# A change to a kernel

A Trainium2 kernel in Tile. Each change is traced through the code before it is run; then its result is given, and at the end why.

## The inputs

From the reference program:

~~~python
D_MODEL = 1024
BATCH = 1
SEQ = 256
DEPTH = 2
N_MIXERS = 2
N_MLA_LAYERS = (DEPTH + 1) // 2
N_SB_LAYERS = DEPTH // 2
BLOCK_Q = 128
EPS = 1e-6
MLA_HEADS = 8
MLA_Q_LORA = 384
MLA_KV_LORA = 256
MLA_NOPE = 128
MLA_ROPE = 64
MLA_V = 128
ROPE_THETA = 10000.0
POS_OFFSET_MAX = 4096
SB_HEADS = 8
SB_HEAD_DIM = D_MODEL // SB_HEADS
MEM_LEN = 256
MEM_HEADS = 4
MEM_HEAD_DIM = 128
D_FF = 4 * D_MODEL
NEG_BIG = -1e30
N_A_LAYERS = DEPTH // 2
N_B_LAYERS = DEPTH - N_A_LAYERS
ALPHA = (2.0 * DEPTH) ** 0.25
BETA = (8.0 * DEPTH) ** -0.25
LN_EPS = 1e-5
NEG_INF = -1e30
RET_HEADS = 4
RET_QK_DIM = D_MODEL // RET_HEADS
RET_V_DIM = 2 * D_MODEL // RET_HEADS
RET_CHUNK = 128
RET_IN = 2 * RET_HEADS * RET_QK_DIM + 2 * RET_HEADS * RET_V_DIM
NSA_HEADS = 16
NSA_GROUPS = 4
NSA_REP = NSA_HEADS // NSA_GROUPS
NSA_HEAD_DIM = D_MODEL // NSA_HEADS
N_BRANCH = 3
CMP_STRIDE = 16
CMP_LEN = 2 * CMP_STRIDE
CMP_HIDDEN = 256
SLC_BLOCK = 64
SLC_TOPK = 16
WINDOW = 512
Q_BLOCK = 128
def setup_inputs(seed=0):
    out = dict(first_inputs(seed))
    for name, value in second_inputs(seed + 1).items():
        if name != "x":
            out[name + "_2"] = value
    return out
def setup_inputs(seed=0):
    import zlib
    import numpy as np
    out = dict(_drawn_inputs(seed))
    spreads = {}
    factors = {'norm_mix': 3.725,
     'norm_cross': 8.0,
     'norm_mem': 7.554,
     'mla_g_q': 8.0,
     'mla_g_kv': 5.909,
     'ada_b_2': 3.32,
     'kv_ada_b_2': 29.213,
     'cmp_pe_2': 8.0,
     'cmp_b1_2': 62.566}
    for name, (base, spread) in spreads.items():
        noise = np.random.default_rng([zlib.crc32(name.encode()), seed]).standard_normal(out[name].shape)
        drawn = base * np.exp(spread * noise) if base else spread * noise
        out[name] = jnp.asarray(drawn.astype(out[name].dtype))
    for name, factor in factors.items():
        out[name] = (out[name] * factor).astype(out[name].dtype)
    return out
~~~

## The kernel

This version passes the check below. Parts that the changes do not touch are left out, as marked.

~~~python
import math
from contextlib import ExitStack
import numpy as np
import concourse.bass as bass
from concourse import mybir
F32 = mybir.dt.float32
F32R = mybir.dt.float32r
F16 = mybir.dt.float16
I32 = mybir.dt.int32
U32 = mybir.dt.uint32
AF = mybir.ActivationFunctionType
ALU = mybir.AluOpType
AX = mybir.AxisListType
PSUM = bass.MemoryType.PSUM
P = 128
S = 256
D = 1024
KT = D // P
EPS = 1e-6
# ... lines 20 to 22 left out
TWO_PI = 2.0 * math.pi
H_MLA, QL, KVL, ROPE = 8, 384, 256, 64
RET_H, RET_DV = 4, 512
NSA_G, NSA_R, HD, CMP_N = 4, 4, 64, 15
PEER_H, NK, TOPK = 8, 128, 16
PART = 64
# ... lines 29 to 36 stand in the diff
    out = []
    for c in cols:
        t = w[:, c].reshape(k, P, P)
        out.append(t)
    return np.concatenate(out, axis=0)
# ... lines 42 to 48 left out
def _pack_t(w, cols=None, group=0):
    if cols is None:
        cols = [slice(i * P, (i + 1) * P) for i in range(w.shape[1] // P)]
    t = _tiles(w, cols)
    if group:
        k = w.shape[0] // P
        head = t[:group * k].reshape(group, k, P, P).transpose(1, 0, 2, 3).reshape(group * k, P, P)
        t = np.concatenate([head, t[group * k:]], axis=0)
    return _grans(t)
# ... lines 58 to 63 left out
def _consts():
# ... lines 65 to 67 left out
    parts = {}
    parts["ident"] = np.eye(P)
    parts["cmask"] = np.concatenate([tri, np.zeros((P, P)), tri], axis=1)
    parts["tril"] = (i[:, None] >= i[None, :]).astype(f)
    m = i[:, None] % 64 == i[None, :] % 64
# ... lines 73 to 83 stand in the diff
    parts["cok"] = ok.astype(f).transpose(1, 0, 2).reshape(P, 2 * CMP_N)
    cols, arrs, at = {}, [], 0
    for n, a in parts.items():
        cols[n] = (at, at + a.shape[1])
        at += a.shape[1]
        arrs.append(np.asarray(a, dtype=f))
    return np.ascontiguousarray(np.concatenate(arrs, axis=1)), cols
def _ret_tables():
# ... lines 92 to 100 left out
    for h in range(RET_H):
        full = []
        for k0, q0 in ((0, 0), (P, P)):
            k = k0 + np.arange(P)
            d = q[None, q0:] - k[:, None]
            full.append(np.where(d >= 0, np.exp(np.maximum(d, 0) * lg[h]), 0.0) * dk ** -0.5)
# ... lines 107 to 112 stand in the diff
        ("norm_mem", _feat(a["norm_mem"])), ("norm_mlp", _feat(a["norm_mlp"])),
        ("norm_final", _feat(a["norm_final"])), ("g_q", _feat(a["mla_g_q"])),
        ("g_kv", _feat(a["mla_g_kv"])), ("ada_b", _feat(a["ada_b_2"])),
# ... lines 116 to 121 stand in the diff
        VEC[n] = (at, at + v.shape[1])
        at += v.shape[1]
    return np.ascontiguousarray(np.concatenate([v for _, v in parts], axis=1))
def pack(a):
# ... lines 126 to 131 left out
    o["consts"] = _consts()[0]
    o["ret_tab"] = _ret_tables()
    w = a["mla_w_dkv"][0]
# ... lines 135 to 141 stand in the diff
        b = h * (P + ROPE)
        r = b + P
        blocks.append(_tiles(uq, [slice(b, b + P),
# ... lines 145 to 152 left out
    o["sb_qk"] = _pack_t(wq, [slice(s * D + h * P, s * D + (h + 1) * P) for h in range(8) for s in range(2)])
    o["sb_v"] = _pack_v(wq[:, 2 * D:])
# ... lines 155 to 161 stand in the diff
        o[f"mlp_out{i}"] = _pack_t(a["mlp_w_out"][i])
    wr = a["ret_w_in_2"][0]
    o["ret_v"] = _pack_v(wr[:, 2 * D:4 * D])
# ... lines 165 to 168 left out
    kv = a["nsa_w_kv_2"]
# ... lines 170 to 183 left out
        np.stack([w2[0], w2[0], w2[1]], axis=2).transpose(1, 0, 2, 3).reshape(P, 2 * 192))
# ... lines 185 to 191 left out
    ada = np.concatenate([a["ada_w_2"][0].T, a["ada_w_2"][1].T, a["kv_ada_w_2"].T], axis=0)
    o["ada"] = np.ascontiguousarray(ada.reshape(112, P, D))
    return o
# ... lines 195 to 209 stand in the diff
        self.next_conv = 0
# ... lines 211 to 245 stand in the diff
            self.skip()
        if self.col == 0:
            self.conv.pop(self.at - 1, None)
# ... lines 249 to 262 left out
class TileSum:
    def __init__(self, k, ps, n, start=True):
        self.k, self.ps, self.n, self.start = k, ps, n, start
    def square(self, i, src):
        sq = self.k.act.tile([P, S], F32, name="sq", bufs=2)
        self.k.nc.scalar.activation(sq, src, AF.Square)
        self.add(i, sq)
    def add(self, i, x):
        k = self.k
        mm = k.nc.tensor.matmul
        if i == 0:
            self.acc = x
        elif i < self.n - 1:
            prev = self.acc
            if i == 1:
                self.acc = k.act.tile([P, S], F32, name="acc", bufs=2)
# ... lines 279 to 287 stand in the diff
        self.defer = []
        self.bg = []
        self.pool_share = 4
# ... lines 291 to 296 left out
    def drain_bg(self):
        while self.bg:
# ... lines 299 to 307 stand in the diff
        return self.const[:, a:b]
    def v(self, name, i):
        a, b = VEC[name]
        assert a + i < b
        return self.vec[:, a + i:a + i + 1]
    def mm3(self, ps, wh, wl, xh, xl, start, stop):
        mm = self.nc.tensor.matmul
        mm(ps, wh, xh, start=start, stop=False)
        mm(ps, wh, xl, start=False, stop=False)
        mm(ps, wl, xh, start=False, stop=stop)
    def lin_head(self, name, xh, xl, kt, evac, psum, tag, pre=None):
        banks = []
        for j in range(GROUP // 2):
# ... lines 321 to 329 stand in the diff
                kw = dict(skip_group_check=True)
# ... lines 331 to 351 stand in the diff
    def lin_v(self, name, xh, xl, kt, cg, evac):
        mm = self.nc.tensor.matmul
        for g in range(cg):
            pt = []
# ... lines 356 to 362 stand in the diff
                    t = slice(b * P, (b + 1) * P)
                    mm(pt[b], xh[:, i, t], wh, start=i == 0, stop=False)
                    mm(pt[b], xl[:, i, t], wh, start=False, stop=False)
                    mm(pt[b], xh[:, i, t], wl, start=False, stop=i == kt - 1)
            for f in d:
                f()
            for b in range(2):
                evac(g, b, pt[b])
    def split(self, h, l, src, scale=None):
        if scale is None:
            self.nc.scalar.activation(h, src, AF.Copy)
            self.nc.vector.tensor_tensor(l, src, h.bitcast(F32), op=ALU.subtract)
        else:
            self.nc.scalar.activation(h, src, AF.Copy, scale=scale)
            self.nc.vector.scalar_tensor_tensor(l, src, scale, h.bitcast(F32), op0=ALU.mult, op1=ALU.subtract)
    def rstd(self, ps, n, eps, pool, name, width=S, out=None):
        nc = self.nc
        v = pool.tile([P, width], F32, name="meanc", bufs=1)
        nc.vector.tensor_scalar(v, ps, 1.0 / n, eps, op0=ALU.mult, op1=ALU.add)
        return self.rstd_of(v, pool, name, width, out)
    def rstd_of(self, v, pool, name, width=S, out=None):
        nc = self.nc
        y = pool.tile([P, width], F32, name="modt", bufs=2)
        t = pool.tile([P, width], F32, name="modt", bufs=2)
        r = (out or pool).tile([P, width], F32, name=name)
        nc.scalar.activation(y, v, AF.Ln)
        nc.scalar.activation(y, y, AF.Exp, scale=-0.5)
        nc.vector.scalar_tensor_tensor(t, y, -0.5, v, op0=ALU.mult, op1=ALU.mult)
        nc.vector.tensor_mul(t, t, y)
        nc.vector.scalar_tensor_tensor(r, t, 1.5, y, op0=ALU.add, op1=ALU.mult)
        return r
    def setup(self):
        nc, ctx, tc = self.nc, self.ctx, self.tc
        cp = ctx.enter_context(tc.tile_pool(name="const", bufs=1))
        self.cp = cp
        self.stream = ctx.enter_context(tc.tile_pool(name="stream", bufs=1))
        self.xp = ctx.enter_context(tc.tile_pool(name="xres", bufs=1))
        arr, self.ccols = _consts()
# ... lines 401 to 415 stand in the diff
        nc.vector.tensor_copy(self.iota8, self.c("iota").unsqueeze(2).to_broadcast([P, P, 8]))
    def open_ps(self):
# ... lines 418 to 431 stand in the diff
        nc.vector.tensor_scalar(t, t, 12582912.0, None, op0=ALU.add)
        nc.vector.tensor_scalar(t, t, -12582912.0, None, op0=ALU.add)
        c1 = 6.28125
# ... lines 435 to 437 left out
        for cst in (c1, c2, c3):
            nc.vector.scalar_tensor_tensor(ang, t, -cst, ang, op0=ALU.mult, op1=ALU.add)
        nc.vector.tensor_scalar(ang, ang, ph, None, op0=ALU.add)
# ... lines 441 to 451 stand in the diff
                t = pool.tile([P, D], F32, name="adaw", bufs=3)
                nc.sync.dma_start(t, self.a["ada"][j])
                tiles[j] = t
# ... lines 455 to 463 left out
        for c0 in (8, 32, 48 + 8, 48 + 32, 96 + 8):
            nc.vector.tensor_scalar(self.mod[:, c0:c0 + 8], self.mod[:, c0:c0 + 8], 1.0, None, op0=ALU.add)
    def norm_begin(self, gname, gi, kts=KT, tag="x", pool=None, bank="sum"):
        st = {}
# ... lines 468 to 474 stand in the diff
    def norm_tile(self, st, n, src):
        st["sum"].square(n, src)
        self.split(st["h"][:, n, :], st["l"][:, n, :], src, self.v(st["g"], st["gi"] + n))
    def norm_finish(self, st, n, name, out=None):
        self.flush()
        return self.rstd(st["ps"], n, EPS, self.act, name, out=out)
    def resid(self, name, oh, ol, kt, nxt, scale=None):
# ... lines 482 to 487 left out
                t = self.act.tile([P, S], F32, name="modt", bufs=2)
# ... lines 489 to 500 left out
    def soft_causal(self, ps, scale, pool, gate=None, sb=3):
# ... lines 502 to 529 left out
        mm = self.nc.tensor.matmul
# ... lines 531 to 534 left out
    class Pipe:
        def __init__(self, steps, lag):
            self.steps, self.lag, self.q = steps, list(lag) + [0], []
        def push(self, h):
            self.q.append([h, 0, None, 0])
            self.run()
# ... lines 541 to 553 left out
        def gen(self):
            while self.q:
                self.run()
# ... lines 557 to 617 stand in the diff
            mm = nc.tensor.matmul
# ... lines 619 to 631 left out
            pipe = self.Pipe([lambda h, _: scores(*h), lambda h, s: tr(h, s), lambda h, t: out(h[0], t)], (2, 1))
            for h in range(H_MLA):
                dst = []
                for j in range(3):
                    t = mp.tile([P, S], F32, name=f"qk{j}", bufs=2)
                    dst.append(t)
# ... lines 638 to 647 stand in the diff
            pipe.drain()
            self.nxt = self.norm_begin("norm_cross", 0)
            self.resid("mla_o", oh, ol, KT, self.nxt)
    def mem_load(self):
        self.memn = self.mempool.tile([P, KT, S], F32, name="memn")
        self.nc.sync.dma_start(self.memn, self.a["memT"])
    def mem_k(self, i, hook=None):
        nc = self.nc
        mp = self.mempool
        mk = self.memkv.tile([P, 4, S], F32, name="memk", bufs=2)
        if i == 0:
            st = self.norm_begin("norm_mem", 0, pool=mp, tag="m", bank="s")
            self.mk, self.mst, self.mem_r = [mk], [st], None
        else:
            st = {"h": mp.tile([P, KT, S], F32R, name="mh", bufs=1), "l": mp.tile([P, KT, S], F32R, name="ml", bufs=1)}
            self.mk.append(mk)
            self.mst.append(st)
# ... lines 665 to 680 stand in the diff
            self.nc.tensor.transpose(pt[:, j * P:(j + 1) * P], r[:, j * P:(j + 1) * P], self.ident)
            self.nc.vector.tensor_copy(dst[:, j:j + 1], pt[:, j * P:j * P + 1])
    def mem_v(self, i):
        mv = self.memkv.tile([P, 2, 512], F32, name="memv", bufs=2)
        self.mv = getattr(self, "mv", []) + [mv]
        def evac_v(g, b, p):
# ... lines 687 to 690 left out
    def cross(self, i):
        nc, tc = self.nc, self.tc
        st = self.nxt
        rs = self.late(st, D, "rs")
        mm = nc.tensor.matmul
        scale = P ** -0.5
        with tc.tile_pool(name="cross", bufs=1, reuse_waits="tile") as mp:
# ... lines 698 to 724 left out
            def out(h, pT):
# ... lines 726 to 728 left out
                self.split(oh[:, h, :], ol[:, h, :], o)
            pipe = self.Pipe([lambda h, _: scores(*h), lambda h, s: tr(h, s), lambda h, t: out(h[0], t)], (2, 1))
# ... lines 731 to 737 stand in the diff
                self.bg.append(pipe.gen())
                self.mem_k(1)
                self.mem_v(1)
            pipe.drain()
            self.nxt = self.norm_begin("norm_mlp", i * KT)
            self.resid(f"xa_o{i}", oh, ol, 4, self.nxt)
    def mlp(self, i):
        nc, tc = self.nc, self.tc
        st = self.nxt
        rs = self.late(st, D, "rs")
        with tc.tile_pool(name="mlp", bufs=1, reuse_waits="tile") as mp:
# ... lines 749 to 760 left out
            r2 = mp.tile([P, S], F32, name="r2")
# ... lines 762 to 767 left out
    def sb(self):
        nc, tc = self.nc, self.tc
        st = self.nxt
        rs = self.late(st, D, "rs")
        mm = nc.tensor.matmul
        scale = P ** -0.5
        with tc.tile_pool(name="sb", bufs=1, reuse_waits="tile") as mp:
            V = mp.tile([P, 2, D], F32, name="V")
# ... lines 776 to 819 left out
            pipe = self.Pipe([lambda h, _: scores(*h), lambda h, s: sums(h, s), lambda h, t: out(h[0], t)], (2, 1))
            for h in range(8):
                dst = []
                for j in range(2):
                    t = mp.tile([P, S], F32, name=f"qk{j}", bufs=2)
                    dst.append(t)
# ... lines 826 to 832 stand in the diff
            self.resid("sb_o", oh, ol, KT, self.nxt)
    def modcol(self, base, n):
        return self.mod[:, base + n:base + n + 1]
    def modulate(self, h, l, src, sc, sh, n, eng=None):
        t = self.act.tile([P, S], F32, name="modt", bufs=2)
        (eng or self.nc.vector).tensor_scalar(t, src, self.modcol(sc, n), self.modcol(sh, n), op0=ALU.mult, op1=ALU.add)
# ... lines 839 to 841 left out
        st = self.nxt
        r = self.norm_finish(st, D, "rs")
        self.h1 = self.act.tile([P, KT, S], F32R, name="xh", bufs=1), self.act.tile([P, KT, S], F32R, name="xl", bufs=1)
# ... lines 845 to 853 left out
    def ret(self):
        nc, tc = self.nc, self.tc
        mm = nc.tensor.matmul
        xh, xl = self.h1
        with tc.tile_pool(name="ret", bufs=1, reuse_waits="tile") as mp:
# ... lines 859 to 861 left out
            V = mp.tile([P, 2, 2048], F32, name="V")
            on = mp.tile([P, 16, S], F32, name="on")
# ... lines 864 to 883 left out
                pss = self.ps.tile([P, S], F32, name="sum", bufs=1)
# ... lines 885 to 887 left out
                    sq = self.act.tile([P, S], F32, name="sq", bufs=2)
# ... lines 889 to 898 left out
            for h in range(RET_H):
# ... lines 900 to 902 left out
                def evac(n, p):
# ... lines 904 to 912 left out
                    nc.vector.tensor_tensor(dst[:, 0, :], dst[:, 0, :], t1, op=ALU.subtract)
                    nc.vector.tensor_mul(dst[:, 1, :], x1, sin)
# ... lines 915 to 928 stand in the diff
# ... lines 929 to 934 left out
        g0, b0 = VEC["ln_g"][0], VEC["ln_b"][0]
# ... lines 936 to 943 left out
        for i, c0 in enumerate((g0, b0)):
# ... lines 945 to 958 left out
        mean = self.act.tile([P, S], F32, name="mean", bufs=1)
        m2 = self.act.tile([P, S], F32, name="meanc", bufs=1)
# ... lines 961 to 963 left out
        nc.vector.tensor_tensor(m2, mean, mean, op=ALU.mult)
# ... lines 965 to 968 left out
        ps = self.ps.tile([P, 2, S], F32, name="sum", bufs=1)
# ... lines 970 to 979 left out
        t = self.act.tile([P, S], F32, name="modt", bufs=2)
# ... lines 981 to 998 left out
    def peer(self, layer):
        nc, tc = self.nc, self.tc
        mm = nc.tensor.matmul
        es = ExitStack()
        hh = self.act.tile([P, KT, S], F32R, name="xh", bufs=1)
        hl = self.act.tile([P, KT, S], F32R, name="xl", bufs=1)
# ... lines 1005 to 1020 left out
        tp = tk.enter_context(tc.tile_pool(name="topk", bufs=1, reuse_waits="tile"))
# ... lines 1022 to 1038 left out
        def evac_q(n, p):
            q = tp.tile([P, S], F32, name="q", bufs=2)
            nc.scalar.copy(q, p)
            def score():
# ... lines 1043 to 1049 left out
                if n % 4 == 3:
                    for b in range(2):
                        s = tp.tile([P, 4, NK], F32, name=f"sc{b}", bufs=3)
                        nc.scalar.copy(s.rearrange("p a b -> p (a b)"), spt[b])
# ... lines 1054 to 1060 stand in the diff
                t = tp.tile(shape, dt, name=f"{name}{b}", bufs=1)
                r.append(t)
            return r
        def route():
            done = 0
# ... lines 1066 to 1141 left out
        share, self.pool_share = self.pool_share, 2
# ... lines 1143 to 1145 left out
        def u_chunks(c0, c1, dst, per=None):
# ... lines 1147 to 1225 left out
        self.pool_share = 1
# ... lines 1227 to 1229 left out
        self.pool_share = share
        v_chunks(G0, LATE, True, False)
        u_chunks(PART + EARLY, 2 * PART, G0)
        self.pool_share = 1
# ... lines 1234 to 1236 left out
        self.pool_share = share
# ... lines 1238 to 1240 left out
        ps = pw.tile([P, 2, S], F32, name="w")
# ... lines 1242 to 1246 left out
    def nsa(self):
        nc, tc = self.nc, self.tc
        mm = nc.tensor.matmul
        with ExitStack() as es:
# ... lines 1251 to 1253 left out
            h1 = self.act.tile([P, KT, S], F32R, name="xh", bufs=1), self.act.tile([P, KT, S], F32R, name="xl", bufs=1)
# ... lines 1255 to 1276 left out
            kc = mp.tile([P, 2, 2, CMP_N], F32, name="kc")
# ... lines 1278 to 1293 left out
            def evac_k(n, p):
                if n < 4:
                    nc.scalar.copy(nat[:, n, :], p)
                    def sw(n=n):
# ... lines 1298 to 1304 stand in the diff
                        nc.scalar.copy(kT[r, (n - 4) // 2, n % 2, e, :], p[r])
            self.lin_head("nsa_k", kh, kl, KT, evac_k, self.ps, "lin")
            self.lin_t("nsa_k", kh, kl, KT, 8, evac_k, first=GROUP)
            def evac_v(g, b, p):
# ... lines 1309 to 1312 left out
            pg = self.ps.tile([P, 2, 256], F32, name="lin")
# ... lines 1314 to 1353 left out
                s = mp.tile([P, 2, 2, CMP_N], F32, name="cs", bufs=3)
# ... lines 1355 to 1414 left out
            def evac_q(n, p):
                q = mp.tile([P, S], F32, name="q", bufs=3)
                nc.scalar.activation(q, p, AF.Copy, scale=HD ** -0.5)
                def go():
                    pipe.push(("c", n, q, 0, 0))
# ... lines 1420 to 1439 stand in the diff
        return [wt(f"peer_q{i}"), chunks(u, 0, PART + EARLY), vchunks(v, 0, late), chunks(u, PART + EARLY, 2 * PART),
# ... lines 1441 to 1455 left out
def body(tc, aps, out, stages=STAGES):
    nc = tc.nc
    with ExitStack() as ctx:
        ctx.enter_context(tc.manual_schedule())
# ... lines 1460 to 1478 stand in the diff
            if s == "mla":
                k.mla()
# ... lines 1481 to 1502 left out
                    k.h1 = (k.act.tile([P, KT, S], F32R, name="xh", bufs=1),
                            k.act.tile([P, KT, S], F32R, name="xl", bufs=1))
# ... lines 1505 to 1541 left out
~~~

## The check

Each version is built for the chip and then run in the instruction-level simulator with its race detector on. The run must end, and the outputs must be finite and agree with the reference within bounds. A version can fail by a data race, a semaphore race, a deadlock, NaN or inf, wrong values, a read of memory that it has not written, or a refusal by the build. The simulator fills memory that was never written with NaN and refuses most reads of bytes that still belong to an earlier tile. Tile gives a tile its slot at its first write; tiles of one tag take their slots in the order in which the code first writes them, while other ready work may be reordered; a deadlock over slots is found when the kernel is built. The race detector takes semaphore waits and drains, with what follows from them, as order. Queue order serves between TensorE's matmuls and transposes, except in the row-tile case below; on another engine it does not order a compute instruction's write after an earlier compute instruction's read, whatever the distance. It also counts as data races, when nothing orders them, two engines on one PSUM bank and 32-partition quadrant, reads included; two matmuls from different row tiles of one tiling mode into one bank and quadrant; and two Pool instructions in which different Q7 cores both read or both write the same 16 partitions, the cores being counted from each operand's start partition. A wait on an engine's compute instruction covers its earlier compute instructions. Most reads of SBUF or PSUM bytes last written under another tensor's name are refused, padding included.

## Change 1, to the kernel above

~~~diff
--- before.py
+++ after.py
@@ -29,8 +29,9 @@
 GROUP = 4
 EARLY = 32
 W_SCALE = 1024.0
-RAW_BUFS = 3
-CONV_BUFS = 3
+RAW_BUFS = 4
+CONV_BUFS = 4
+AHEAD = 4
 STAGES = ("mla", "cross0", "mlp0", "sb", "cross1", "mlp1", "final", "ret", "peer0", "nsa", "peer1")
 def _tiles(w, cols):
     k = w.shape[0] // P
@@ -73,11 +74,6 @@
     parts["dup"] = m.astype(f)
     parts["swap"] = (i[:, None] == (i[None, :] + 64) % P).astype(f)
     parts["iota"] = np.broadcast_to(i[None, :], (P, P))
-    inv = (f(10000.0) ** (-np.arange(0, ROPE, 2, dtype=f) / f(ROPE))).astype(f)
-    ph = np.zeros(P)
-    ph[:64] = 0.5 * math.pi
-    ph[64:96] = math.pi
-    parts["rope"] = np.stack([np.tile(inv, 4), ph, ph / TWO_PI], axis=1)
     t = np.arange(S).reshape(2, P)
     ok = (np.arange(CMP_N) * 16 + 31)[None, None, :] <= t[:, :, None]
     parts["cneg"] = np.where(ok, 0.0, NEG).transpose(1, 0, 2).reshape(P, 2 * CMP_N)
@@ -107,6 +103,13 @@
         dec.append(np.concatenate(full, axis=1))
     return np.ascontiguousarray(np.concatenate([cos, sin] + dec, axis=1).astype(f))
 VEC = {}
+def _rope_cols():
+    f = np.float32
+    inv = (f(10000.0) ** (-np.arange(0, ROPE, 2, dtype=f) / f(ROPE))).astype(f)
+    ph = np.zeros(P)
+    ph[:64] = 0.5 * math.pi
+    ph[64:96] = math.pi
+    return np.stack([np.tile(inv, 4), ph, ph / TWO_PI], axis=1).astype(f)
 def _vectors(a):
     parts = [
         ("norm_mix", _feat(a["norm_mix"])), ("norm_cross", _feat(a["norm_cross"])),
@@ -116,6 +119,7 @@
         ("kv_ada_b", _feat(a["kv_ada_b_2"])), ("ln_g", _feat(a["ln_g_2"])),
         ("ln_b", _feat(a["ln_b_2"])), ("cmp_b1", _feat(a["cmp_b1_2"])),
         ("cmp_pe", a["cmp_pe_2"].reshape(2, 16, 2, HD).transpose(2, 3, 0, 1).reshape(P, 32)),
+        ("rope", _rope_cols()),
     ]
     at = 0
     for n, v in parts:
@@ -135,7 +139,7 @@
     pe = QL + KVL
     half = ROPE // 2
     rope_cols = np.concatenate([np.arange(pe, pe + ROPE), np.arange(pe + half, pe + ROPE), np.arange(pe, pe + half)])
-    o["mla_dkv"] = _pack_t(w, [slice(i * P, (i + 1) * P) for i in range(5)] + [rope_cols])
+    o["mla_dkv"] = _pack_t(w, [slice(i * P, (i + 1) * P) for i in range(5)] + [rope_cols], group=GROUP)
     uq, ukv = a["mla_w_uq"][0], a["mla_w_ukv"][0]
     blocks = []
     for h in range(H_MLA):
@@ -155,7 +159,7 @@
     o["sb_o"] = _pack_t(a["sb_w_o"][0])
     for i in range(2):
         o[f"xa_q{i}"] = _pack_t(a["xa_w_q"][i])
-        o[f"xa_k{i}"] = _pack_t(a["xa_w_kv"][i][:, :512])
+        o[f"xa_k{i}"] = _pack_t(a["xa_w_kv"][i][:, :512], group=GROUP)
         o[f"xa_v{i}"] = _pack_v(a["xa_w_kv"][i][:, 512:])
         o[f"xa_o{i}"] = _pack_t(a["xa_w_o"][i])
         o[f"mlp_in{i}"] = _pack_t(a["mlp_w_in"][i])
@@ -195,15 +199,8 @@
 class Stream:
     def __init__(self, k, plan):
         self.k = k
-        self.units = []
-        self.grans = []
-        self.names = []
-        for name, units in plan:
-            for ap, n in units:
-                for j in range(n):
-                    self.grans.append((len(self.units), j))
-                    self.names.append(name)
-                self.units.append((ap, n))
+        self.grans = [g for _, gs in plan for g in gs]
+        self.names = [name for name, gs in plan for _ in gs]
         self.raw = {}
         self.conv = {}
         self.next_dma = 0
@@ -211,35 +208,30 @@
         self.at = 0
         self.col = 0
     def start(self):
-        while self.next_dma < min(RAW_BUFS, len(self.units)):
+        while self.next_dma < min(RAW_BUFS, len(self.grans)):
             self._dma()
-            if self.next_dma == 2:
-                self.k.late_loads()
+            self.k.early_load(self.next_dma - 1)
     def _dma(self):
-        u = self.next_dma
-        ap, n = self.units[u]
-        raw = self.k.stream.tile([P, 2, 1024], F32, name="raw", bufs=RAW_BUFS)
-        self.k.nc.sync.dma_start(raw[:, :n, :], ap)
-        self.raw[u] = raw
+        g = self.next_dma
+        raw = self.k.stream.tile([P, 1024], F32, name="raw", bufs=RAW_BUFS)
+        self.k.nc.sync.dma_start(raw, self.grans[g])
+        self.raw[g] = raw
         self.next_dma += 1
     def _conv(self):
         g = self.next_conv
-        u, j = self.grans[g]
         k = self.k
-        raw = self.raw[u]
+        raw = self.raw.pop(g)
         h = k.stream.tile([P, 1024], F32R, name="wh", bufs=CONV_BUFS)
         l = k.stream.tile([P, 1024], F32R, name="wl", bufs=CONV_BUFS)
-        k.nc.scalar.activation(h, raw[:, j, :], AF.Copy)
-        eng = k.nc.gpsimd if k.pool_share and g % k.pool_share == 0 else k.nc.vector
-        eng.tensor_tensor(l, raw[:, j, :], h.bitcast(F32), op=ALU.subtract)
+        k.nc.scalar.activation(h, raw, AF.Copy)
+        eng = k.nc.gpsimd if k.pool_share and (g + 1) % k.pool_share == 0 else k.nc.vector
+        eng.tensor_tensor(l, raw, h.bitcast(F32), op=ALU.subtract)
         self.conv[g] = (h, l)
         self.next_conv += 1
-        if j + 1 == self.units[u][1]:
-            del self.raw[u]
-            if self.next_dma < len(self.units):
-                self._dma()
+        if self.next_dma < len(self.grans):
+            self._dma()
     def ahead(self):
-        while self.next_conv < min(max(self.at + CONV_BUFS, 2) if self.at else 2, len(self.grans)):
+        while self.next_conv < min(max(self.at + AHEAD, 2) if self.at else 2, len(self.grans)):
             self._conv()
     def block(self, name, cols):
         if self.col + cols > 1024:
@@ -279,9 +271,9 @@
             k.nc.gpsimd.tensor_tensor(self.acc, prev, x, op=ALU.add)
         if i == self.n - 2:
             acc = self.acc
-            k.defer.append(lambda: mm(self.ps, k.ones, acc, start=self.start, stop=False, skip_group_check=True))
+            k.later(lambda: mm(self.ps, k.ones, acc, start=self.start, stop=False, skip_group_check=True))
         if i == self.n - 1:
-            k.defer.append(lambda: mm(self.ps, k.ones, x, start=False, stop=True, skip_group_check=True))
+            k.later(lambda: mm(self.ps, k.ones, x, start=False, stop=True, skip_group_check=True))
 class Kern:
     def __init__(self, tc, aps, ctx):
         self.tc, self.nc, self.a, self.ctx = tc, tc.nc, aps, ctx
@@ -299,9 +291,17 @@
             self.tick()
     def logexp(self):
         self.nc.scalar.preload_act_table_set("natural_log_exp_and_others")
+    def later(self, f, tiles=1):
+        self.defer.append([tiles, f])
+    def due(self, cap=3):
+        for d in self.defer:
+            d[0] -= 1
+        run = [d for d in self.defer if d[0] <= 0][:cap]
+        self.defer = [d for d in self.defer if d not in run]
+        return [f for _, f in run]
     def flush(self):
         d, self.defer = self.defer, []
-        for f in d:
+        for _, f in d:
             f()
     def c(self, name):
         a, b = self.ccols[name]
@@ -321,9 +321,11 @@
             t = psum.tile([P, 2, S], F32, name=tag)
             banks.append(t)
         mm = self.nc.tensor.matmul
+        done = 0
         for i in range(kt):
-            if pre:
-                pre(i)
+            while pre and done < min(i + 5, kt):
+                pre(done)
+                done += 1
             for n in range(GROUP):
                 wh, wl = self.ws.block(name, P)
                 o = banks[n // 2][:, n % 2, :]
@@ -331,21 +333,16 @@
                 mm(o, wh, xh[:, i, :], start=i == 0 and n % 2 == 0, stop=False, **kw)
                 mm(o, wh, xl[:, i, :], start=False, stop=False, **kw)
                 mm(o, wl, xh[:, i, :], start=False, stop=i == kt - 1, **kw)
-            if pre:
-                self.flush()
+        self.flush()
         for n in range(GROUP):
             evac(n, banks[n // 2][:, n % 2, :])
-    def lin_t(self, name, xh, xl, kt, nt, evac, psum=None, tag="lin", pre=None, first=0):
+    def lin_t(self, name, xh, xl, kt, nt, evac, psum=None, tag="lin", first=0):
         for n in range(first, nt):
             ps = (psum or self.ps).tile([P, S], F32, name=tag)
-            d, self.defer = self.defer, []
+            d = self.due()
             for i in range(kt):
                 wh, wl = self.ws.block(name, P)
-                if pre and n == 0:
-                    pre(i)
                 self.mm3(ps, wh, wl, xh[:, i, :], xl[:, i, :], i == 0, i == kt - 1)
-                if pre and n == 0:
-                    self.flush()
             for f in d:
                 f()
             evac(n, ps)
@@ -356,7 +353,7 @@
             for b in range(2):
                 ps = self.ps.tile([P, 512], F32, name="lin")
                 pt.append(ps)
-            d, self.defer = self.defer, []
+            d = self.due()
             for i in range(kt):
                 wh, wl = self.ws.block(name, 512)
                 for b in range(2):
@@ -401,15 +398,21 @@
         self.const = cp.tile([P, arr.shape[1]], F32, name="consts")
         self.vec = cp.tile([P, self.a["vec"].shape[1]], F32, name="vecs")
         self.X = self.xp.tile([P, KT, S], F32, name="X")
-        nc.scalar.dma_start(self.vec, self.a["vec"])
-        for i in range(0, KT, 2):
-            nc.scalar.dma_start(self.X[:, i:i + 2, :], self.a["xT"][:, i:i + 2, :])
+        nc.sync.dma_start(self.vec, self.a["vec"])
         self.mod = cp.tile([P, 112], F32, name="mod")
         self.ident = self.c("ident")
         self.ones = cp.tile([P, P], F32, name="onesm")
         nc.vector.memset(self.ones, 1.0)
-    def late_loads(self):
-        self.nc.sync.dma_start(self.const, self.a["consts"])
+    def early_load(self, u):
+        x = lambda c0, c1: self.nc.sync.dma_start(self.X[:, c0:c1, :], self.a["xT"][:, c0:c1, :])
+        if u == 0:
+            x(0, 2)
+        elif u == 1:
+            x(2, 4)
+            x(4, 6)
+            x(6, 8)
+        elif u == 3:
+            self.nc.sync.dma_start(self.const, self.a["consts"])
     def iota_table(self):
         nc, cp = self.nc, self.cp
         self.iota8 = cp.tile([P, P, 8], F16, name="iota8")
@@ -418,14 +421,16 @@
         es = ExitStack()
         self.ps = es.enter_context(self.tc.tile_pool(name="ps", bufs=3, space=PSUM, reuse_waits="tile"))
         return es
+    def rope_load(self):
+        self.cs = self.mempool.tile([P, S], F32, name="cs")
+        self.pos = self.act.tile([P, S], I32, name="modt", bufs=2)
+        self.nc.sync.dma_start(self.pos, self.a["pos"])
     def rope_table(self):
         nc, tp = self.nc, self.act
-        self.cs = self.mempool.tile([P, S], F32, name="cs")
-        pi = tp.tile([P, S], I32, name="modt", bufs=2)
-        nc.scalar.dma_start(pi, self.a["pos"])
+        pi = self.pos
         ang = tp.tile([P, S], F32, name="mean", bufs=1)
         t = tp.tile([P, S], F32, name="meanc", bufs=1)
-        inv, ph, pht = (self.c("rope")[:, i:i + 1] for i in range(3))
+        inv, ph, pht = (self.v("rope", i) for i in range(3))
         nc.vector.tensor_copy(ang, pi)
         nc.vector.tensor_scalar(ang, ang, inv, None, op0=ALU.mult)
         nc.vector.tensor_scalar(t, ang, 1.0 / TWO_PI, pht, op0=ALU.mult, op1=ALU.add)
@@ -441,11 +446,19 @@
         nc.vector.tensor_scalar(ang, ang, 3.1415925, -3.1415925, op0=ALU.min, op1=ALU.max)
         nc.scalar.activation(self.cs, ang, AF.Sin)
     def silu_c(self):
+        nc = self.nc
         self.crow = self.adap.tile([P, D], F32, name="crow", bufs=1)
-        self.nc.scalar.dma_start(self.crow, self.a["crow"])
-        self.nc.scalar.activation(self.crow, self.crow, AF.Silu)
+        e = self.adap.tile([P, D], F32, name="adaw", bufs=3)
+        nc.sync.dma_start(self.crow, self.a["crow"])
+        nc.scalar.activation(e, self.crow, AF.Exp, scale=-1.0)
+        nc.scalar.activation(e, e, AF.Ln, bias=1.0)
+        nc.scalar.activation(e, e, AF.Exp, scale=-1.0)
+        nc.vector.tensor_tensor(self.crow, self.crow, e, op=ALU.mult)
     def ada_gen(self):
-        nc, pool, crow = self.nc, self.adap, self.crow
+        nc, pool = self.nc, self.adap
+        self.silu_c()
+        yield
+        crow = self.crow
         tiles = {}
         for j in range(112 + 2):
             if j < 112:
@@ -468,7 +481,7 @@
         pool = pool or self.act
         st["h"] = pool.tile([P, kts, S], F32R, name=tag + "h", bufs=1)
         st["l"] = pool.tile([P, kts, S], F32R, name=tag + "l", bufs=1)
-        st["ps"] = self.ps.tile([P, S], F32, name=bank, bufs={"sum": 1, "s": 2}[bank])
+        st["ps"] = self.ps.tile([P, S], F32, name=bank, bufs={"sum": 1, "o": 1, "s": 2}[bank])
         st["g"], st["gi"], st["kts"] = gname, gi, kts
         st["sum"] = TileSum(self, st["ps"], kts)
         return st
@@ -557,61 +570,58 @@
                 yield
     def mla(self):
         nc, tc, ps = self.nc, self.tc, self.ps
-        st = self.norm_begin("norm_mix", 0)
+        self.mem_load()
+        st = self.norm_begin("norm_mix", 0, bank="s")
         rs = self.late(st, D, "rs")
         with tc.tile_pool(name="mla", bufs=1, reuse_waits="tile") as mp:
-            lat = mp.tile([P, 6, S], F32, name="lat")
-            cq = kv = None
             cq = self.norm_begin("g_q", 0, 3, "cq", mp)
+            ckv = self.norm_begin("g_kv", 0, 2, "ckv", mp, bank="o")
             krot = mp.tile([P, S], F32, name="krot")
-            kvt = {}
-            kps = self.ps.tile([P, S], F32, name="o", bufs=1)
+            kpe = mp.tile([P, S], F32, name="kpe")
+            rqcs = mp.tile([P, S], F32, name="rqcs")
+            rkcol = mp.tile([P, 2], F32, name="rkcol")
+            V = mp.tile([P, 2, D], F32, name="V")
+            rr = {}
             def evac(n, p):
-                r = rs()
-                nc.vector.tensor_tensor(lat[:, n, :], p, r, op=ALU.mult)
                 if n < 3:
-                    self.norm_tile(cq, n, lat[:, n, :])
+                    self.norm_tile(cq, n, p)
                 elif n < 5:
-                    sq = self.act.tile([P, S], F32, name="sq", bufs=2)
-                    nc.scalar.activation(sq, lat[:, n, :], AF.Square)
-                    self.defer.append(lambda: nc.tensor.matmul(kps, self.ones, sq, start=n == 3, stop=n == 4))
+                    self.norm_tile(ckv, n - 3, p)
                 else:
-                    kc = mp.tile([P, S], F32, name="kc")
-                    nc.vector.tensor_tensor(kc, lat[:, 5, :], self.cs, op=ALU.mult)
-                    def rot():
-                        pk = self.ps.tile([P, S], F32, name="t", bufs=1)
-                        nc.tensor.matmul(pk, self.c("dup"), kc, start=True, stop=True)
-                        nc.scalar.copy(krot, pk)
-                    self.defer.append(rot)
+                    nc.scalar.copy(kpe, p)
             def lat_norms(n):
-                if n != 0:
-                    return
-                kvt["rq"] = self.norm_finish(cq, QL, "rq", mp)
-                rkv = self.rstd(kps, KVL, EPS, self.act, "rkv", out=mp)
-                for i in range(2):
-                    nc.vector.tensor_tensor(lat[:, 3 + i, :], lat[:, 3 + i, :], rkv, op=ALU.mult)
-                    self.split(kvt["h"][:, i, :], kvt["l"][:, i, :], lat[:, 3 + i, :], self.v("g_kv", i))
-                nc.vector.tensor_tensor(rqcs, kvt["rq"], self.cs, op=ALU.mult)
-            kvt["h"] = mp.tile([P, 2, S], F32R, name="kvh")
-            kvt["l"] = mp.tile([P, 2, S], F32R, name="kvl")
+                if n == KT - 1:
+                    rr["x"] = r = rs()
+                    r2 = self.act.tile([P, S], F32, name="mean", bufs=1)
+                    nc.vector.tensor_mul(r2, r, r)
+                    for key, st, m in (("q", cq, QL), ("k", ckv, KVL)):
+                        v = self.act.tile([P, S], F32, name="meanc", bufs=1)
+                        nc.vector.scalar_tensor_tensor(v, st["ps"], 1.0 / m, r2, op0=ALU.mult, op1=ALU.mult)
+                        nc.vector.tensor_scalar(v, v, EPS, None, op0=ALU.add)
+                        rr[key] = self.rstd_of(v, self.act, "r" + key, out=mp)
+                        nc.vector.tensor_mul(rr[key], rr[key], r)
+                    nc.vector.tensor_tensor(rqcs, rr["q"], self.cs, op=ALU.mult)
+                    nc.vector.tensor_tensor(kpe, kpe, self.cs, op=ALU.mult)
+                    nc.vector.tensor_tensor(kpe, kpe, r, op=ALU.mult)
             def pre(i):
-                if i == 4:
-                    self.mem_load()
                 self.norm_tile(st, i, self.X[:, i, :])
                 if i == KT - 1:
                     self.rope_table()
-                    self.silu_c()
                     self.logexp()
-            self.lin_t("mla_dkv", st["h"], st["l"], KT, 6, evac, pre=pre)
-            rqcs = mp.tile([P, S], F32, name="rqcs")
-            V = mp.tile([P, 2, D], F32, name="V")
+            self.lin_head("mla_dkv", st["h"], st["l"], KT, evac, self.ps, "lin", pre=pre)
+            self.lin_t("mla_dkv", st["h"], st["l"], KT, 6, evac, first=GROUP)
             def evac_v(g, b, p):
-                nc.scalar.copy(V[:, b, g * 512:(g + 1) * 512], p)
+                if g == 0 and b == 0:
+                    pk = self.ps.tile([P, S], F32, name="o", bufs=1)
+                    nc.tensor.matmul(pk, self.c("dup"), kpe, start=True, stop=True)
+                    nc.scalar.copy(krot, pk)
+                    self.cols(rr["k"], rkcol)
+                nc.scalar.activation(V[:, b, g * 512:(g + 1) * 512], p, AF.Copy, scale=rkcol[:, b:b + 1])
+            self.mem_k(0, lat_norms)
             self.iota_table()
-            self.mem_k(0, lat_norms)
             self.bg.append(self.ada_gen())
-            rq = kvt["rq"]
-            self.lin_v("mla_v", kvt["h"], kvt["l"], 2, 2, evac_v)
+            rq = rr["q"]
+            self.lin_v("mla_v", ckv["h"], ckv["l"], 2, 2, evac_v)
             scale = (P + ROPE) ** -0.5
             oh = mp.tile([P, KT, S], F32R, name="oh")
             ol = mp.tile([P, KT, S], F32R, name="ol")
@@ -638,10 +648,10 @@
                 def evac_q(n, p):
                     nc.vector.tensor_tensor(dst[n], p, (rq, rqcs)[n], op=ALU.mult)
                 def evac_k(n, p):
-                    nc.scalar.copy(dst[2], p)
+                    nc.vector.tensor_tensor(dst[2], p, rr["k"], op=ALU.mult)
                 self.lin_t("mla_heads", cq["h"], cq["l"], 3, 2, evac_q)
-                self.lin_t("mla_heads", kvt["h"], kvt["l"], 2, 1, evac_k)
-                self.defer.append(lambda h=h, dst=dst: pipe.push((h, dst)))
+                self.lin_t("mla_heads", ckv["h"], ckv["l"], 2, 1, evac_k)
+                self.later(lambda h=h, dst=dst: pipe.push((h, dst)), 2)
             self.flush()
             self.bg.append(pipe.gen())
             self.mem_v(0)
@@ -665,16 +675,18 @@
         def pre(n):
             if i == 0:
                 self.norm_tile(st, n, self.memn[:, n, :])
+                if hook:
+                    hook(n)
             else:
                 self.split(st["h"][:, n, :], st["l"][:, n, :], self.memn[:, n, :], self.v("norm_mem", i * KT + n))
         def evac_k(n, p):
-            if self.mem_r is None:
-                self.mem_r = self.norm_finish(st, D, "memr", self.mempool)
-                self.mem_col = self.mempool.tile([P, 2], F32, name="memcol")
-            nc.vector.tensor_tensor(mk[:, n, :], p, self.mem_r, op=ALU.mult)
-            if hook:
-                hook(n)
-        self.lin_t(f"xa_k{i}", st["h"], st["l"], KT, 4, evac_k, pre=pre)
+            nc.scalar.copy(mk[:, n, :], p)
+        self.lin_head(f"xa_k{i}", st["h"], st["l"], KT, evac_k, self.ps, "lin", pre=pre)
+        if self.mem_r is None:
+            self.mem_r = self.norm_finish(st, D, "memr", self.mempool)
+            self.mem_col = self.mempool.tile([P, 2], F32, name="memcol")
+        for n in range(4):
+            nc.gpsimd.tensor_tensor(mk[:, n, :], mk[:, n, :], self.mem_r, op=ALU.mult)
     def cols(self, r, dst):
         pt = self.ps.tile([P, 512], F32, name="t", bufs=1)
         for j in range(2):
@@ -731,7 +743,7 @@
             def evac(n, p):
                 q = mp.tile([P, S], F32, name="q", bufs=2)
                 nc.vector.tensor_tensor(q, p, rs(), op=ALU.mult)
-                self.defer.append(lambda: pipe.push((n, q)))
+                self.later(lambda: pipe.push((n, q)))
             self.lin_t(f"xa_q{i}", st["h"], st["l"], KT, 4, evac)
             self.flush()
             if i == 0:
@@ -826,7 +838,7 @@
                 def evac(n, p):
                     nc.vector.tensor_tensor(dst[n], p, box["r"], op=ALU.mult)
                 self.lin_t("sb_qk", st["h"], st["l"], KT, 2, evac)
-                self.defer.append(lambda h=h, dst=dst: pipe.push((h, dst)))
+                self.later(lambda h=h, dst=dst: pipe.push((h, dst)))
             self.flush()
             pipe.drain()
             self.nxt = self.norm_begin("norm_cross", KT)
@@ -915,14 +927,14 @@
                     nc.gpsimd.tensor_mul(t2, x2, cos)
                     nc.vector.tensor_tensor(dst[:, 1, :], dst[:, 1, :], t2, op=ALU.add)
                 self.lin_t("ret_qk", xh, xl, KT, 4, evac)
-                self.defer.append(lambda h=h, q=q, k=k: pipe.push((h, (q, k))))
+                self.later(lambda h=h, q=q, k=k: pipe.push((h, (q, k))))
             def evac_g(n, p):
                 sg = mp.tile([P, S], F32, name="sg", bufs=2)
                 nc.scalar.activation(sg, p, AF.Silu)
                 nc.vector.tensor_mul(sg, sg, on[:, n, :])
                 self.split(yh[:, n, :], yl[:, n, :], sg)
                 if pipe.q:
-                    self.defer.append(pipe.run)
+                    self.later(pipe.run)
             self.lin_t("ret_g", xh, xl, KT, 16, evac_g)
             self.flush()
             pipe.drain()
@@ -1054,7 +1066,7 @@
                         for j in range(4):
                             work.append(lambda b=b, j=j, s=s: top16(sv[b][:, n - 3 + j, :], si[b][:, n - 3 + j, :],
                                                                     s[:, j, :]))
-            self.defer.append(score)
+            self.later(score)
         def tile2(shape, dt, name):
             r = []
             for b in range(2):
@@ -1298,7 +1310,7 @@
                         t = self.ps.tile([P, S], F32, name="o", bufs=1)
                         mm(t, self.c("swap"), nat[:, n, :], start=True, stop=True)
                         zbuild(n // 2, n % 2, t)
-                    self.defer.append(sw)
+                    self.later(sw)
                 else:
                     for e in range(2):
                         r = slice(e * 64, (e + 1) * 64)
@@ -1420,20 +1432,18 @@
                     for e in range(2):
                         for br in range(2):
                             pipe.push(("d", n, q, e, br))
-                self.defer.append(go)
+                self.later(go)
             self.lin_t("nsa_q", h1[0], h1[1], KT, 8, evac_q)
             self.flush()
             pipe.drain()
             self.ln_resid("nsa_o", oh, ol, KT, 1, 0)
 def plan_of(stages, a):
     def wt(name):
-        ap = a[name]
-        n = ap.shape[0]
-        return name, [(ap[g:min(g + 2, n)].rearrange("g p c -> p g c"), min(2, n - g)) for g in range(0, n, 2)]
+        return name, [a[name][g] for g in range(a[name].shape[0])]
     def chunks(name, c0, c1):
-        return name, [(a[name][c:c + 2].rearrange("g p c -> p g c"), 2) for c in range(c0, c1, 2)]
+        return name, [a[name][c] for c in range(c0, c1)]
     def vchunks(name, c0, c1):
-        return name, [(a[name][:, c:c + 2, :], 2) for c in range(c0, c1, 2)]
+        return name, [a[name][:, c, :] for c in range(c0, c1)]
     def peer(i):
         u, v = f"peer_u{i}", f"peer_v{i}"
         late = PART - EARLY
@@ -1460,19 +1470,18 @@
         k = Kern(tc, aps, ctx)
         k.setup()
         k.ws = Stream(k, plan_of(stages, aps))
-        k.ws.start()
         k.act = ctx.enter_context(tc.tile_pool(name="act", bufs=1))
         k.ps_es = k.open_ps()
         b1 = ExitStack()
-        one = any(s in stages for s in ("mla", "sb"))
         k.memkv = b1.enter_context(tc.tile_pool(name="memkv", bufs=1))
         k.adap = b1.enter_context(tc.tile_pool(name="ada", bufs=1))
         mem = ExitStack()
         if "mla" in stages:
             k.mempool = mem.enter_context(tc.tile_pool(name="mem", bufs=1))
+            k.rope_load()
+        k.ws.start()
         if "mla" not in stages:
             k.iota_table()
-            k.silu_c()
             k.logexp()
             k.bg.append(k.ada_gen())
         for s in stages:
~~~

### Trace

1. Hunks in order.
- Constants: `RAW_BUFS`/`CONV_BUFS` become 4, `AHEAD = 4` is new.
- `rope` moves from `consts` to `vec`.
- `mla_dkv` and `xa_k` are packed with `group=GROUP`.
- `Stream` takes one granule per DMA, raw is `[P,1024]`, and `start` calls `early_load`.
- `defer` holds `[tiles, f]`; `due` has a cap of 3.
- `lin_head` runs `pre` five ahead and flushes once; `lin_t` loses `pre`.
- `setup` loads X, vec and consts on sync; `rope_load` is split off.
- `silu_c` uses Exp/Ln/Exp and moves into `ada_gen`.
- `norm_begin` admits bank `o`.
- `mla` drops `lat` and adds `ckv`, `kpe`, `rkcol`; `mem_k` goes to `lin_head` and scales mk on gpsimd.
- `plan_of` lists single granules; `body` reorders `start`.

2. Stream shapes. `a[name][g]` is `[P,1024]`; `a[name][:, c, :]` is `[P,1024]`; both match raw. `start` gives u = 0..3, so X[0:2], then X[2:8] in three DMAs, then consts at u = 3, which is reached because `RAW_BUFS` is 4. All eight X slices are written. `_conv` pops g and issues g+4, so `raw[g]` always exists. Stream bytes per partition: before 3*8192 + 6*4096 = 49152; after 4*4096 + 8*4096 = 49152. No growth.

3. Does `AHEAD` overrun four conversion slots? At granule `at`, conversions reach at+3. Live are at..at+3, four; at+3 takes the slot of at-1, whose matmuls were traced before `self.conv.pop(self.at - 1, None)`. No cycle.

4. Packing. `mla_dkv` has 6 columns of 8 tiles, 48. The first 32 become (8,4): i outer, n inner, as `lin_head` asks; the last 16 follow for `lin_t(..., first=GROUP)`, n = 4, 5. `xa_k` has 4*8 = 32, all head. `rope_cols` is 64+32+32 = 128 wide. The order agrees.

5. Rope. `_rope_cols` is `[128,3]`: 32*4 inverse frequencies and two phase columns. `self.v("rope", i)` with i = 0..2 passes the assert. `vec` is loaded before use. `pos` holds a `modt` slot from `rope_load`; its reader is `tensor_copy(ang, pi)` in `pre(7)`, before later `modt` users in the mla path. Tag, dtype and writer are in order.

6. `lin_head` on mla. `pre` runs 0..4 at i=0, then 5, 6, 7 at i = 1, 2, 3. Can the `sq` tag (two slots) lock? In the X norm sq0..sq6 are released by gpsimd adds, and sq7 by the deferred matmul that `self.flush()` emits before any evac. Then cq: the first square is a square of n=0; n=1 makes acc and defers mm(acc); n=2 defers mm(sq2). ckv n=3 has i = 0 = n-2, so acc = x and mm(start) is deferred. Three are pending. `lin_t` n=4: `due` takes exactly three and emits them after its matmuls, before evac(4) needs the slot of sq2. evac(4) defers the stop matmul, emitted at n=5. Slots always free earlier in code.

7. PSUM banks. lin 3, sum 1, s 2, o 1, t 1 make 8. X norm uses one `s`, norm_mem the other; cq `sum`; ckv `o`. `pk` takes `o` after `lat_norms` read the ckv sum. Later users of `s` come after `rs()` and `norm_finish` read theirs. Each of these norm sums has its own bank, so its `start` clears no neighbour; within a `lin` bank only n%2 == 0 starts, which the Trainium skill's PSUM page allows as `first_mm` on the first matmul of the bank with disjoint columns.

8. evac of bank halves: ACT squares half 1 while DVE may still subtract from half 0 of one bank. Both are accesses to one tile, and Tile serializes any same-bank pair of two engines within a tensor. Closed.

9. Numbers of the late normalization. Before: latent = p*r, then its rstd. Now the mean of p² times r² plus EPS gives the same rstd, multiplied by r. cq and ckv carry p*g; q gets rq, nope-k gets `rr["k"]`, V gets `rkcol[:, b:b+1]` per token, k rope gets cs and r. `rqcs` = rq*cs. The ones-matmul makes every row of rk equal, so `cols` extracts the right column. `scalar_tensor_tensor(v, st["ps"], ...)` has one PSUM input. Copy with a pointer scale already occurs in `split`. Algebra holds.

10. Writes before reads. kpe is written at n=5, scaled in `lat_norms`, read in `evac_v`. `lat_norms` runs in `pre(7)` of `mem_k(0)`, before `rq = rr["q"]`. `rs()` presumably calls `norm_finish` (the `late` lines are left out); a flush there emits the norm_mem matmuls already deferred, correctly. `mean` is reused after Sin read `ang`; `meanc` rotates in order.

11. `mem_k`. mk is copied unscaled, then multiplied in place by `mem_r` on gpsimd, in SBUF, all operands starting at partition 0, so each core keeps its own partitions. `mem_r` exists for i=1. `mh`/`ml` for i=1 reuse slots after `mem_v(0)`.

12. `silu_c`: exp(-ln(1+exp(-x)))*x is silu. `e` takes an `adaw` slot, released by the vector multiply; the third ada DMA waits for that, and the multiply depends on the crow DMA issued earlier on sync. No cycle.

13. `due`. With tiles=2, push h runs at head h+1's second tile, so the `qk` tiles of head h are read before head h+2 writes them: two slots suffice. In nsa four `sw` items are due at n=4; three run, the fourth at n=5, well before n=8. `d not in run` compares lists; equal entries arise only for `pipe.run`, one per tile, and `pipe.drain()` finishes the rest. Sum matmuls stay in FIFO order.

14. Removed names: `one`, `late_loads` and `lin_t`'s `pre` have no printed user left; left-out lines are not judged.

15. Weighing: no fault follows. The riskiest new access is the `sq` slot reuse with three deferred matmuls under a cap of 3; `run = [d for d in self.defer if d[0] <= 0][:cap]` takes all three before evac(4). The forecast is a pass.

Verdict before the run: it passes the check (chance of passing: 77 in 100).

### Result

The version passed the check.

## Why change 1 passed

A near version deadlocked:

~~~text
DeadlockException: Deadlock detected!
Tile sum_112 (needed by I-353, InstMatmult from kernel.py::284) is waiting for a slot of tag 'sum' (without tag= or offset=, a tile's tag is its name) of pool 'ps' (bufs=1); all of that tag's slots are held by sum_106.
Tile raw_365 (needed by I-366, InstDMACopy from kernel.py::224) is waiting for a slot of tag 'raw' (without tag= or offset=, a tile's tag is its name) of pool 'stream' (bufs=3); all of that tag's slots are held by raw_158, raw_202, raw_278.
[cut]
~~~

From that version to this one (the hunks that bear on the fault; 18 others are left out):

~~~diff
--- before.py
+++ after.py
@@ -282,7 +272,7 @@
         if i == self.n - 2:
             acc = self.acc
-            k.defer.append(lambda: mm(self.ps, k.ones, acc, start=self.start, stop=False, skip_group_check=True))
+            k.later(lambda: mm(self.ps, k.ones, acc, start=self.start, stop=False, skip_group_check=True))
         if i == self.n - 1:
-            k.defer.append(lambda: mm(self.ps, k.ones, x, start=False, stop=True, skip_group_check=True))
+            k.later(lambda: mm(self.ps, k.ones, x, start=False, stop=True, skip_group_check=True))
 class Kern:
     def __init__(self, tc, aps, ctx):
@@ -578,5 +572,5 @@
         nc, tc, ps = self.nc, self.tc, self.ps
         self.mem_load()
-        st = self.norm_begin("norm_mix", 0)
+        st = self.norm_begin("norm_mix", 0, bank="s")
         rs = self.late(st, D, "rs")
         with tc.tile_pool(name="mla", bufs=1, reuse_waits="tile") as mp:
@@ -597,5 +591,5 @@
                     nc.scalar.copy(kpe, p)
             def lat_norms(n):
-                if n == 1:
+                if n == KT - 1:
                     rr["x"] = r = rs()
                     r2 = self.act.tile([P, S], F32, name="mean", bufs=1)
~~~

The riskiest place is tag `sum`, which has one slot. `mla` opens the X norm and then `cq`, and the X sum stays live until `rs()` in `lat_norms`, during `mem_k(0)`. The `cq` matmuls are deferred from evacs 1 and 2 and issued in the `mla_dkv` tail, before that read. In this version `self.norm_begin("norm_mix", 0, bank="s")` puts the X sum in one of the two `s` slots; `norm_mem` takes the other, `ckv` takes `o`, and `cq` has `sum` to itself.

The near version had `self.norm_begin("norm_mix", 0)`, so X and `cq` shared `sum`. The message fits: sum_112, wanted by I-353, a matmul at kernel.py::284 (by its hunk, the opening TileSum matmul), waits for sum_106, likely the X sum. The reader that frees it, `rs()`, stands later in the code. Sum matmuls behind I-353 hold both `sq` slots, so the Square of evac(4) and with it the vector work before `rs()` cannot proceed; the raw_365 entry fits as a consequence. The cut part of the message may hold more.

The rule comes from the check's text and the message: a slot goes to a tile at first write, in code order, and must first be freed. Changing only the bank: not run.

On a chip. No chip run of this version is shown, and a pass in the simulator leaves that open.

The trace in hindsight. Step 7 decided it: "X norm uses one `s`, norm_mem the other; cq `sum`; ckv `o`" is the separation the near version lacked. Step 1 is inexact in one place, which step 2 puts right: `setup` itself loads only `vec`, and `early_load`, called from `Stream.start`, loads X and the consts. The recount agrees: 49152 bytes on both sides in step 2, eight banks in step 7, three pending matmuls with the fourth at n=5 in step 6. Step 15 ranked the `sq` slots riskiest; the near run points at `sum` instead. The pass settles, for the simulator, the doubts on `sq`, the cap of 3 and the `adaw` wait. Step 10 ("presumably calls `norm_finish`") guessed at the left-out `late`; step 14 left unseen users unjudged.

To carry over. When a change delays the read of a PSUM sum, list each sum open at once with its tag and slot count, and check that the read that frees a slot precedes, in code order, the next tile's first write.
